# A change to a kernel

A Trainium2 kernel in raw Bass. Each change is traced through the code before it is run; then its result is given, and at the end why.

## The inputs

From the reference program:

~~~python
D_MODEL = 1024
BATCH = 1
SEQ = 512
DEPTH = 1
DEC_BATCH = 8
DEC_SEQ = 1
PAST_LEN = 2048
PAGE_SIZE = 128
HEAD_DIM = 64
N_HEADS = 8
N_KV_HEADS = 2
GROUP = N_HEADS // N_KV_HEADS
ATTN_WIDTH = N_HEADS * HEAD_DIM
KV_WIDTH = N_KV_HEADS * HEAD_DIM
POOL_WIDTH = D_MODEL - ATTN_WIDTH
POOL_WINDOWS = (2, 4, 8, 16)
POOL_GROUP = POOL_WIDTH // len(POOL_WINDOWS)
POOL_BUF = max(POOL_WINDOWS) - 1
IN_WIDTH = ATTN_WIDTH + 2 * KV_WIDTH + POOL_WIDTH
WINDOW = 128
ATTN_BLOCK = 128
N_BUCKETS = 32
MAX_EXACT = 16
REL_MAX_DIST = 128
N_EXPERTS = 32
TOP_K = 4
D_FF = D_MODEL
SWIGLU_LIMIT = 7.0
SWIGLU_ALPHA = 1.702
MOE_BLOCK = 128
EPS = 1e-6
NEG_INF = -1e30
kernel_name = "hybrid_swa_pool_moe_adaln_step"
_drawn_inputs = setup_inputs
def setup_inputs(seed: int = 0) -> dict:
    key = jax.random.key(seed)
    ks = jax.random.split(key, 26)
    def nrm(k, shape, scale):
        return jax.random.normal(k, shape, jnp.float32) * scale
    W_BUF = min(WINDOW, PAST_LEN)
    D = D_MODEL
    return {
        'x_prompt': nrm(ks[0], (BATCH, SEQ, D), 1.0),
        'x_sample': nrm(ks[1], (DEC_BATCH, DEC_SEQ, D), 1.0),
        'cache_k': nrm(ks[2], (DEPTH, DEC_BATCH, W_BUF, N_KV_HEADS, HEAD_DIM), 1.0),
        'cache_v': nrm(ks[3], (DEPTH, DEC_BATCH, W_BUF, N_KV_HEADS, HEAD_DIM), 1.0),
        'state_pool': nrm(ks[4], (DEPTH, DEC_BATCH, POOL_BUF, POOL_WIDTH), 1.0),
        'c_prompt': nrm(ks[5], (BATCH, D), 1.0),
        'c_sample': nrm(ks[6], (DEC_BATCH, D), 1.0),
        'rel_bias': nrm(ks[7], (N_BUCKETS, N_HEADS), 0.5),
        'norm_mix': 1.0 + nrm(ks[8], (DEPTH, D), 0.1),
        'w_ada': nrm(ks[9], (DEPTH, D, 6 * D), D ** -0.5),
        'b_ada': nrm(ks[10], (DEPTH, 6 * D), 0.02),
        'w_in': nrm(ks[11], (DEPTH, D, IN_WIDTH), D ** -0.5),
        'q_norm': 1.0 + nrm(ks[12], (DEPTH, HEAD_DIM), 0.1),
        'k_norm': 1.0 + nrm(ks[13], (DEPTH, HEAD_DIM), 0.1),
        'sinks': nrm(ks[14], (DEPTH, N_HEADS), 1.0),
        'w_pool': nrm(ks[15], (DEPTH, len(POOL_WINDOWS), POOL_GROUP, POOL_GROUP), POOL_GROUP ** -0.5),
        'pool_scale': 0.5 + nrm(ks[16], (DEPTH, POOL_WIDTH), 0.1),
        'w_out': nrm(ks[17], (DEPTH, D, D), D ** -0.5),
        'norm_ffn': 1.0 + nrm(ks[18], (DEPTH, D), 0.1),
        'w_router': nrm(ks[19], (DEPTH, D, N_EXPERTS), D ** -0.5),
        'b_router': nrm(ks[20], (DEPTH, N_EXPERTS), 0.01),
        'w1': nrm(ks[21], (DEPTH, N_EXPERTS, D, 2 * D_FF), D ** -0.5),
        'b1': nrm(ks[22], (DEPTH, N_EXPERTS, 2 * D_FF), 0.01),
        'w2': nrm(ks[23], (DEPTH, N_EXPERTS, D_FF, D), D_FF ** -0.5),
        'b2': nrm(ks[24], (DEPTH, N_EXPERTS, D), 0.01),
    }
def setup_inputs(seed=0):
    import zlib
    import numpy as np
    out = dict(_drawn_inputs(seed))
    spreads = {}
    factors = {'b1': 8.0, 'b2': 8.0}
    for name, (base, spread) in spreads.items():
        noise = np.random.default_rng([zlib.crc32(name.encode()), seed]).standard_normal(out[name].shape)
        drawn = base * np.exp(spread * noise) if base else spread * noise
        out[name] = __import__('jax').numpy.asarray(drawn.astype(out[name].dtype))
    for name, factor in factors.items():
        out[name] = (out[name] * factor).astype(out[name].dtype)
    return out
~~~

## The kernel

This version passes the check below. Parts that the changes do not touch are left out, as marked.

~~~python
from contextlib import ExitStack
import numpy as np
import concourse.bass as bass
from concourse import mybir
from concourse.alu_op_type import AluOpType as ALU
ACT = mybir.ActivationFunctionType
AX_X = mybir.AxisListType.X
F32, F32R, BF16, I32, U32 = (mybir.dt.float32, mybir.dt.float32r, mybir.dt.bfloat16, mybir.dt.int32,
                             mybir.dt.uint32)
P = 128
D = 1024
SEQ, NS = 512, 8
TOK = SEQ + NS
HD, NH, NKV, GROUP = 64, 8, 2, 4
# ... lines 15 to 20 left out
TP = SEQ // P
TT = TP + 1
ROWS = [P] * TP + [NS]
TURN = [0, 1, 2, TP, 3]
KC = D // P
LINE = 3 * P - 1
# ... lines 27 to 42 left out
N_ROWS = 3 * NE + 352
# ... lines 44 to 68 left out
for after, unit in zip(FREED, LOADS[RING:]):
# ... lines 70 to 87 left out
    total, at = [0] * RING, {}
    for unit in LOADS:
        total[SLOT[unit]] += 16 * unit_dmas(*unit)
        at[unit] = total[SLOT[unit]]
# ... lines 92 to 103 left out
def build(nc, i, o):
    m = Record()
    m.i, m.o = i, o
    with ExitStack() as ctx:
# ... lines 108 to 114 left out
        def at(name, shape, dt, offset):
            return nc.alloc_sbuf_tensor_at(name, shape, dt, offset=offset)
# ... lines 117 to 121 left out
        m.bank = [ctx.enter_context(nc.psum_tensor(f"bank{b}", [P, 512], F32)) for b in range(8)]
        m.ident = small("ident", [P, P])
# ... lines 124 to 128 left out
        m.vecsT = small("vecsT", [P, 12])
        m.modT = small("modT", [P, 16, 9])
        m.g1T = small("g1T", [P, KC, 9])
# ... lines 132 to 139 left out
        m.den = small("den", [P, NH])
        m.rden = small("rden", [P, NH])
        m.sinks_bc = small("sinks_bc", [P, NH])
# ... lines 143 to 150 left out
        m.bias64 = small("bias64", [64, P + 1])
# ... lines 152 to 164 left out
        m.w_in = at("w_in_sb", [P, KC, IN_W], F32, wproj0)
        m.w_out = at("w_out_sb", [P, KC, D], F32, wproj0)
        m.Kc = at("Kc", [P, NS, P], F32, raw0 + 6 * SLOT_B)
        m.relrep = at("relrep", [NE + 1, NH], F32, raw0 + 6 * SLOT_B)
        m.Vc = at("Vc", [P, NS, P], F32, raw0 + 6 * SLOT_B + 4096)
        H0 = raw0 + UNITS * SLOT_B
# ... lines 171 to 176 left out
        m.line = at("line", [NH, LINE], F32, raw0 + 4 * SLOT_B)
        m.late_rows = at("late_rows", [9, 4 * D], F32, raw0 + 4 * SLOT_B)
        m.crow = at("crow", [9, D], F32, raw0 + 4 * SLOT_B + 12288)
        m.ada_more = [at(f"ada_more{n}", [P, 2048], F32, H0 + place) for n, place in enumerate((81216, 89600, 41216))]
        m.bada_01 = at("bada_01", [9, 2 * D], F32, H0 + 68928)
        m.xs = at("xs", [P, TT, D], F32, H0)
        m.hT = at("hT", [P, KC, TOK], F32, H0 + 20480)
# ... lines 184 to 188 left out
        m.U = at("U", [P, 4, BUF + SEQ], F32, H0 + 52160)
        m.Us = at("Us", [P, 4, NS], F32, H0 + 60608)
        m.xn = at("xn", [P, 2, D], F32, H0 + 60736)
        m.bias = at("bias", [P, NH, 2 * P], F32, H0 + 60736)
        m.gm_s = at("gm_s", [NS, D], F32, H0 + 60736)
        m.g2_s = at("g2_s", [NS, D], F32, H0 + 64832)
        m.bb = at("bb", [NE, 3 * D], F32, H0 + 68928)
# ... lines 196 to 202 stand in the diff
        m.sT = at("sT", [P, 64], F32, H0 + 77120)
        m.P64 = at("P64", [64, P], F32, H0 + 77376)
        m.PTs = at("PTs", [P, 64], F32, H0 + 77888)
        m.attn = at("attn", [P, NH * HD], F32, H0 + 81216)
# ... lines 207 to 209 left out
        m.la = at("la", [P, BUF + SEQ], F32, H0 + 83264)
        m.lb = at("lb", [P, BUF + SEQ], F32, H0 + 85376)
        m.dT = at("dT", [P, SEQ], F32, H0 + 87488)
# ... lines 213 to 218 left out
        m.mrow = at("mrow", [9, 2, 512], F32, H0 + 101888)
        m.ulast = at("ulast", [BUF, PW], F32, H0 + 101888)
        m.uslast = at("uslast", [NS, PW], F32, H0 + 81216)
        m.w_router = at("w_router_sb", [P, KC, NE], F32, H0 + 87488)
        m.oh_s = at("oh_s_sb", [NE + 1, P + 1], F32, H0 + 105984)
        m.relb = at("relb", [NE + 1, NH], F32, H0 + 106528)
        m.rel64 = at("rel64", [NE + 1, NS, NH], F32, H0 + 106560)
# ... lines 226 to 261 left out
        m.rows = et("rows_sb", [P, N_ROWS])
# ... lines 263 to 322 left out
def head(nc, m):
    i, o, bank, sem = m.i, m.o, m.bank, m.sem
# ... lines 325 to 331 left out
    s.mt_tr = signal("mt_tr")
    s.modT_ready = signal("modT_ready")
    s.us_rows = signal("us_rows")
    s.zs_ready = signal("zs_ready")
# ... lines 336 to 343 left out
    win_in = [signal(f"win_in{n}") for n in range(4)]
# ... lines 345 to 351 left out
    s.vecs_ready = signal("vecs_ready")
# ... lines 353 to 360 left out
    s.xT_act = signal("xT_act")
    s.xT_dve = signal("xT_dve")
    s.ada_used = signal("ada_used")
    s.h_ready = signal("h_ready")
    s.rel_ready = signal("rel_ready")
    s.line_tr = signal("line_tr")
    s.line_ready = signal("line_ready")
    s.skew_out = signal("skew_out")
    s.bias_in = signal("bias_in")
    s.bias64_tr = signal("bias64_tr")
    s.bias64_ready = signal("bias64_ready")
    s.bb_hi_done = signal("bb_hi_done")
    s.bb_lo_done = signal("bb_lo_done")
    s.bb_out = signal("bb_out")
    s.z_ready = signal("z_ready")
    s.sq_ready = signal("sq_ready")
    s.vt_ready = signal("vt_ready")
# ... lines 378 to 381 left out
    s.qk_ready = signal("qk_ready")
# ... lines 383 to 387 left out
    s.Us_ready = signal("Us_ready")
# ... lines 389 to 424 left out
    s.mr_ready = signal("mr_ready")
# ... lines 426 to 459 left out
    ADA = 24
    CHUNKS = ADA // 2
    WHOLE = 8
    BB_ALL = 10 * 16
# ... lines 464 to 466 left out
    def ada_unit(n):
        a = ada_place(n)
# ... lines 469 to 475 stand in the diff
        if (p, u) in EARLY:
            raw, landed = m.early[p, u][:], m.early_in
        else:
            raw, landed = m.raw[:, SLOT[p, u], :], m.raw_in[SLOT[p, u]]
        if (p, u) == LAST_UNIT:
            f = 2 * (u - W1_UNITS)
            rows = w2[ds(e), f * P:(f + 2) * P, :].rearrange("e (p k) n -> p (e k) n", k=2)
            sp.dma_start(raw[:, 0:D], rows[:, 0, :]).then_inc(landed, 16)
            sp.dma_start(raw[:, D:2 * D], rows[:, 1, :]).then_inc(m.early_in, 16)
# ... lines 485 to 499 left out
    with nc.Block() as block:
        @block.sync
        def _(sp):
            sp.dma_start(m.crow[0:NS, :], i["c_sample"]).then_inc(s.c_in, 16)
            sp.dma_start(m.crow[NS:NS + 1, :], i["c_prompt"]).then_inc(s.c_in, 16)
            def load_x(t):
# ... lines 506 to 512 stand in the diff
                src = i["w_ada"][0, half * 512:(half + 1) * 512, c * 512:(c + 1) * 512]
                sp.dma_start(ada_unit(n).rearrange("p (k n) -> p k n", k=4),
                             src.rearrange("(k p) n -> p k n", p=P)).then_inc(ada_in[ada_place(n)], 16)
# ... lines 516 to 531 stand in the diff
                    sp.wait_ge(s.skew_out, 16)
                    sp.dma_start(m.late_rows[:], i["b_ada"][0:1, 2 * D:6 * D].to_broadcast([9, 4 * D])
                                 ).then_inc(s.bada_in, 16)
                if n in (12, 14, 16, 18):
                    if n == 12:
                        sp.wait_ge(s.z_ready, TT)
# ... lines 538 to 544 left out
            sp.wait_ge(s.bb_out, BB_ALL)
            sp.wait_ge(s.mod_out, 3 * 16)
            def load_bc(k, dst):
                sp.dma_start(dst[:], m.modd[k, NS:NS + 1, :].to_broadcast([P, D])).then_inc(s.bc_in, 16)
            sp.wait_ge(s.ada_used, ADA)
# ... lines 550 to 560 left out
            sp.wait_ge(s.bias64_tr, 1)
# ... lines 562 to 567 left out
            def store_rows(t):
                n = TURN.index(t)
                sp.wait_ge(s.h2_ready, n + 1)
                sp.dma_start(m.h2d[tok(t), :], m.h2[0:ROWS[t], n % 2, :]).then_inc(h2_free[n % 2], 16)
                sp.dma_start(y_rows(o, t), m.xs[0:ROWS[t], t, :]).then_inc(m.x1_out, 16)
# ... lines 573 to 587 left out
        def _(gp):
            gp.memset(m.ident[:], 0.0).then_inc(s.pad_ready, 1)
# ... lines 590 to 594 left out
            for dst, src in ((m.relb[0:NE, :], i["rel_bias"]),
# ... lines 596 to 600 left out
                gp.dma_start(dst, src).then_inc(s.small_in, 16)
# ... lines 602 to 611 left out
            for n in range(4):
                gp.wait_ge(win_in[n], 16)
            gp.wait_ge(s.mr_ready, WHOLE // 2)
            gp.dma_start(m.bb[:, 0:2 * D], i["b1"][0]).then_inc(s.bb_in, 16)
            gp.dma_start(m.bb[:, 2 * D:3 * D], i["b2"][0]).then_inc(s.bb_in, 16)
            for dst, src in ((m.sinks_bc[:], i["sinks"].to_broadcast([P, NH])),
# ... lines 618 to 622 left out
                gp.dma_start(dst, src).then_inc(s.small_in, 16)
            gp.dma_start(m.yd[tok(TP), :], m.zero[0:NS, :]).then_inc(s.zero_out, 16)
# ... lines 625 to 627 left out
            gp.wait_ge(s.line_ready, 1)
            gp.dma_start(m.skew.rearrange("h (p n) -> h p n", n=LINE),
                         m.line[:].unsqueeze(1).to_broadcast([NH, P, LINE])).then_inc(s.skew_out, 16)
# ... lines 631 to 638 left out
            rows = m.bd.rearrange("e (s l) c -> e s l c", l=2)
            gp.dma_start(rows[:, :, 0, :], m.bb_hi[:].rearrange("e (s c) -> e s c", c=512)).then_inc(s.bb_out, 16)
            gp.dma_start(rows[:, :, 1, :], m.bb_lo[:].rearrange("e (s c) -> e s c", c=512)).then_inc(s.bb_out, 16)
            for l, part in enumerate((m.bb_hi, m.bb_lo)):
                up, down = part[:, 0:2 * D], part[:, 2 * D:3 * D].rearrange("e (q c) -> e q c", c=256)
                of = m.bd_32.rearrange("e (a q l) c -> e a l q c", a=2, l=2)[:, :, l]
                for sec in range(2):
                    cols = slice(256 * sec, 256 * sec + 256)
                    gp.dma_start(of[:, 0, :, cols], up[:, D * sec:D * sec + D].rearrange("e (q c) -> e q c", c=256)
                                 ).then_inc(s.bb_out, 16)
                    gp.dma_start(of[:, 1, :, cols], down).then_inc(s.bb_out, 16)
            gp.wait_ge(s.bb_out, BB_ALL)
            gp.dma_start(m.nf[:], i["norm_ffn"].to_broadcast([9, D])).then_inc(s.nf_in, 16)
            gp.wait_ge(s.kv_in, 32)
            gp.wait_ge(s.qk_ready, TT)
            gp.wait_ge(s.vt_ready, TT)
# ... lines 655 to 660 left out
            gp.wait_ge(s.us_rows, 2)
            gp.dma_start(su[:, BUF - 1], m.uslast[:]).then_inc(s.new_out, 16)
# ... lines 663 to 665 left out
            for g, w in enumerate(WINDOWS):
# ... lines 667 to 669 left out
                while step < w:
                    dst = (m.la, m.lb)[k % 2]
# ... lines 672 to 716 left out
            gp.dma_start(m.rows[:], i["rows"].to_broadcast([P, N_ROWS])).then_inc(s.rows_in, 16)
# ... lines 718 to 721 left out
            for v, dst in ((0, m.gm_s), (2, m.g2_s), (1, m.s2_s)):
                gp.dma_start(dst[:], m.modd[v, 0:NS, :]).then_inc(s.bcs_in, 16)
# ... lines 724 to 729 left out
            for n, t in enumerate(TURN[:3]):
                R = ROWS[t]
# ... lines 732 to 744 left out
            gp.wait_ge(s.bb_out, BB_ALL)
        @block.scalar
        def _(act):
# ... lines 748 to 752 left out
            def norm_x(t):
                R = ROWS[t]
# ... lines 755 to 768 left out
            def take_x(t):
                act.wait_ge(s.x_tr, 2 * t + 1)
                R = ROWS[t]
                nc.scalar.copy(m.hT[:, 0:4, tok(t)],
                               bank[0][:].rearrange("p (k n) -> p k n", k=4)[:, :, 0:R]).then_inc(s.xT_act, 1)
# ... lines 774 to 778 left out
            act.wait_ge(s.ada_used, WHOLE)
            act.wait_ge(s.mr_ready, WHOLE // 2)
            act.wait_ge(s.bb_in, 32)
            nc.scalar.copy(m.bb_hi[:], m.bb[:]).then_inc(s.bb_hi_done, 1)
            def take_qT(t):
                act.wait_ge(s.qk_tr, t + 1)
                if not t:
                    act.wait_ge(s.zero_out, 16)
# ... lines 787 to 805 stand in the diff
                nc.scalar.activation(m.sq[0:R, 512:640], zk[0:R, 0:KVW], ACT.Square).then_inc(s.sq_ready, 1)
                nc.scalar.copy(m.vt[0:R, t, :], zk[0:R, KVW:2 * KVW]).then_inc(s.vt_ready, 1)
                act.wait_ge(s.hss_ready, t + 1)
                if t:
                    act.wait_ge(s.qk_ready, t)
# ... lines 811 to 815 left out
            for g in range(4):
# ... lines 817 to 819 left out
                nc.scalar.copy(m.U[:, g, BUF:], bank[4 + g][:]).then_inc(s.U_ready, 1)
            def exps(t, heads):
# ... lines 822 to 825 left out
                c0 = 0 if t else P
                for h in heads:
                    row = m.Pb[t % 2][:, h, c0:]
                    e = nc.scalar.activation(row, row, ACT.Exp, bias=m.negm[:, h:h + 1], accum_out=m.den[:, h:h + 1])
                    if h % 2:
                        e.then_inc(s.p_ready, 1)
                if heads[-1] == NH - 1:
                    nc.scalar.activation(m.esink[:], m.esink[:], ACT.Exp).then_inc(s.e_ready, 1)
            def take_PT(t, pairs):
                for j in pairs:
# ... lines 836 to 838 left out
                    if t:
                        nc.scalar.copy(m.PT[:, j % 2, :], bank[j % 2][:]).then_inc(s.pt_ev, 1)
                    else:
                        nc.scalar.copy(m.PT[:, j % 2, :].rearrange("p (a b n) -> p a b n", a=2, b=2)[:, :, 1, :],
                                       bank[j % 2][:].rearrange("p (a b n) -> p a b n", a=2, b=2)[:, :, 1, :]
                                       ).then_inc(s.pt_ev, 1)
            def take_attn(t):
                act.wait_ge(s.at_tr, t + 1)
                nc.scalar.copy(m.mixT[:, 0:4, tok(t)],
                               bank[3][:].rearrange("p (k n) -> p k n", k=4)).then_inc(s.at_ev, 1)
            exps(0, range(NH))
            for t in range(TP):
# ... lines 851 to 857 left out
                if t < TP - 1:
                    exps(t + 1, range(4 if t else 0, NH))
                act.wait_ge(s.pm_ready, t + 1)
                nc.scalar.activation(m.mixT[:, 4 + t, 0:SEQ], bank[4][:], ACT.Copy,
                                     scale=m.vecsT[:, 8 + t:9 + t]).then_inc(s.pm_done, 1)
            take_attn(TP - 1)
            act.wait_ge(s.pms_ready, 1)
            for g in range(4):
                nc.scalar.activation(m.mixT[:, 4 + g, SEQ:TOK], bank[2][:, g * NS:(g + 1) * NS], ACT.Copy,
                                     scale=m.vecsT[:, 8 + g:9 + g]).then_inc(s.pms_done, 1)
# ... lines 868 to 877 left out
            def take_h2T(t):
                n = TURN.index(t)
                for half in range(2):
# ... lines 881 to 883 left out
                    nc.scalar.copy(m.h2T[:, 4 * half:4 * half + 4, 0:ROWS[t]],
                                   bank[half][:].rearrange("p (k n) -> p k n", k=4)[:, :, 0:ROWS[t]]
                                   ).then_inc(s.h2T_ready, 1)
            def store_rows(t):
                n = TURN.index(t)
                act.wait_ge(s.h2_ready, n + 1)
                act.dma_start(m.h2d[tok(t), :], m.h2[0:ROWS[t], n % 2, :]).then_inc(h2_free[n % 2], 16)
                act.dma_start(y_rows(o, t), m.xs[0:ROWS[t], t, :]).then_inc(m.x1_last, 16)
            def gate_exps(t):
                R = ROWS[t]
# ... lines 894 to 930 left out
        def _(v):
            steps = [0]
            def step(ins):
                ins.then_inc(s.vector_step, 1)
                steps[0] += 1
                v.wait_ge(s.vector_step, steps[0])
            v.memset(m.eps[:], EPS).then_inc(s.eps_ready, 1)
            v.wait_ge(s.vecs_tr, 1)
# ... lines 939 to 951 stand in the diff
                    added = v.tensor_tensor(row, row, ada_bank[c][32 * q:32 * q + 9, :], ALU.add)
                if c in (8, 9):
                    step(added)
                    v.wait_ge(s.nf_in, 16)
                    added = v.scalar_tensor_tensor(row, row, 1.0, m.nf[:, c % 2 * 512:c % 2 * 512 + 512], ALU.add,
                                                   ALU.mult)
                added.then_inc(s.mr_ready, 1)
            for t in range(TT):
                R = ROWS[t]
                v.wait_ge(s.rms_ready, t + 1)
                v.reciprocal(m.rstd[0:R, t:t + 1], m.rstd[0:R, t:t + 1]).then_inc(s.rstd_ready, 1)
                if t:
                    v.wait_ge(s.x_tr, 2 * t)
                    v.tensor_copy(m.hT[:, 4:8, tok(t - 1)],
                                  bank[1][:].rearrange("p (k n) -> p k n", k=4)).then_inc(s.xT_dve, 1)
                if t in (2, TP):
                    mod_row(t // 2 - 1)
            v.wait_ge(s.x_tr, 2 * TT)
            v.tensor_copy(m.hT[:, 4:8, tok(TP)],
                          bank[1][:].rearrange("p (k n) -> p k n", k=4)[:, :, 0:NS]).then_inc(s.xT_dve, 1)
# ... lines 972 to 998 stand in the diff
                v.wait_ge(s.qk_tr, t + 1)
# ... lines 1000 to 1008 stand in the diff
                v.tensor_reduce(m.hss[0:R, :], m.sq[0:R, :].rearrange("p (h d) -> p h d", d=HD), AX_X,
                                ALU.add).then_inc(s.hss_ready, 1)
# ... lines 1011 to 1015 left out
                v.tensor_tensor(m.qn[0:R, :].rearrange("p (h d) -> p h d", d=HD),
                                zq[0:R, :].rearrange("p (h d) -> p h d", d=HD),
                                m.hrs[0:R, 0:NH].unsqueeze(2).to_broadcast([R, NH, HD]), ALU.mult)
                keys = m.kn[0:R, t // TP, :].rearrange("p (g d) -> p g d", d=HD)
                v.tensor_tensor(keys, zk[0:R, 0:KVW].rearrange("p (g d) -> p g d", d=HD),
                                m.hrs[0:R, NH:].unsqueeze(2).to_broadcast([R, NKV, HD]), ALU.mult).then_inc(s.kn_raw, 1)
                v.wait_ge(s.kn_raw, 2 * t + 1)
                v.tensor_tensor(m.qn[0:R, :].rearrange("p (h d) -> p h d", d=HD),
                                m.qn[0:R, :].rearrange("p (h d) -> p h d", d=HD),
                                m.qn_bc[0:R, :].unsqueeze(1).to_broadcast([R, NH, HD]), ALU.mult)
                v.tensor_tensor(keys, keys, m.kn_bc[0:R, :].unsqueeze(1).to_broadcast([R, NKV, HD]),
                                ALU.mult).then_inc(s.kn_raw, 1)
                v.wait_ge(s.kn_raw, 2 * t + 2)
                v.tensor_copy(m.kd[0:R, :, 0, :], keys)
                v.tensor_copy(m.kd[0:R, :, 1, :], keys).then_inc(s.qk_ready, 1)
                if t:
# ... lines 1032 to 1038 stand in the diff
            v.wait_ge(s.spT_ready, 1)
            for g, w in enumerate(WINDOWS):
                step(v.tensor_reduce(m.dTs[:, g, :], m.spT[:, g, :, BUF + 1 - w:], AX_X, ALU.add))
            v.wait_ge(s.Us_ready, 1)
            step(v.tensor_tensor(m.dTs[:], m.dTs[:], m.Us[:], ALU.add))
            for g, w in enumerate(WINDOWS):
                v.scalar_tensor_tensor(m.dTs[:, g, :], m.dTs[:, g, :], 1.0 / w, m.Us[:, g, :], ALU.mult,
                                       ALU.subtract).then_inc(s.dTs_ready, 1)
            def scores(t):
                c0 = 0 if t else P
                if not t:
                    v.wait_ge(s.bias_in, NH * 16)
                for j in range(4):
                    v.wait_ge(s.sc_ready, 4 * t + j + 1)
                    g, odd = j // 2, j % 2
                    heads = slice(4 * g + odd, 4 * g + odd + 3, 2)
                    if t >= 2:
                        v.wait_ge(s.pt_tr, 4 * (t - 2) + 2 * g + 2)
                    v.scalar_tensor_tensor(m.Pb[t % 2][:, heads, c0:],
                                           bank[4 + j][:].rearrange("p (a n) -> p a n", a=2)[:, :, c0:],
                                           HD ** -0.5, m.bias[:, heads, c0:], ALU.mult,
                                           ALU.add).then_inc(s.sc_used, 1)
            def maxima(t):
                c0 = 0 if t else P
                v.wait_ge(s.sc_used, 4 * t + 4)
                step(v.tensor_reduce(m.m8[:], m.Pb[t % 2][:, :, c0:], AX_X, ALU.max))
# ... lines 1065 to 1073 left out
            def normed(t):
# ... lines 1075 to 1081 left out
                v.tensor_tensor(m.attn[:].rearrange("p (h d) -> p h d", d=HD),
                                bank[3][:].rearrange("p (h d) -> p h d", d=HD),
                                m.rden[:].unsqueeze(2).to_broadcast([P, NH, HD]), ALU.mult).then_inc(s.attn_ready, 1)
            v.wait_ge(s.bb_out, BB_ALL)
# ... lines 1086 to 1089 left out
            for t in range(TP):
# ... lines 1091 to 1093 left out
                mod_row(2 * t + 4)
# ... lines 1095 to 1103 left out
            for g in range(NKV):
                for q in range(GROUP):
                    src = 64 * (q % 2)
                    v.tensor_copy(m.qsT[64 * g:64 * g + 64, g, :, q],
                                  m.qT[src:src + 64, 2 * g + q // 2, SEQ:TOK]).then_inc(s.qs_ready, 1)
            v.wait_ge(s.ur_tr, 1)
            v.tensor_copy(m.ulast[:], bank[0][0:BUF, :]).then_inc(s.ur_ready, 1)
            def sample_softmax():
                v.wait_ge(s.s_tr, 1)
                v.wait_ge(s.bias64_ready, 1)
# ... lines 1114 to 1116 left out
                v.tensor_tensor(m.s64[:, 0:1], m.s64[:, 0:1], m.bias64[:, P:P + 1], ALU.max).then_inc(s.s_step, 1)
                v.wait_ge(s.s_step, 1)
                v.tensor_scalar(m.s64[:, 1:2], m.s64[:, 0:1], -1.0, None, ALU.mult).then_inc(s.s_step, 1)
                v.tensor_tensor(m.s64[:, 3:4], m.bias64[:, P:P + 1], m.s64[:, 0:1], ALU.subtract).then_inc(s.s_step, 1)
# ... lines 1121 to 1157 left out
            def mixed(t):
# ... lines 1159 to 1167 left out
                for a in range(parts):
                    cs = slice(D // parts * a, D // parts * (a + 1))
# ... lines 1170 to 1207 left out
        def _(pe):
            mm, tr = nc.tensor.matmul, nc.tensor.transpose
            pe.wait_ge(s.ident_ready, 1)
            pe.wait_ge(s.vecs_in, 2 * 16)
            tr(bank[7][:, 0:12], m.vrow[:], m.ident[0:12, 0:12]).then_inc(s.vecs_tr, 1)
            pe.wait_ge(s.c_act, 1)
            for k in range(KC):
                last = tr(bank[6][:, 9 * k:9 * k + 9], m.crow[:, k * P:(k + 1) * P], m.ident[0:9, 0:9])
# ... lines 1216 to 1224 stand in the diff
                for k in range(4):
                    last = mm(ada_bank[c][32 * k:32 * k + 9, :], m.cT[:, 4 * half + k, :],
                              ada_unit(n)[:, k * 512:(k + 1) * 512], start=half == 0, stop=half == 1)
                last.then_inc(s.ada_used, 1)
            def turn_x(t):
                R = ROWS[t]
                pe.wait_ge(s.xn_ready, t + 1)
                for half in range(2):
                    if t:
                        pe.wait_ge((s.xT_act, s.xT_dve)[half], t)
                    for k in range(4):
                        c = 4 * half + k
# ... lines 1237 to 1260 stand in the diff
                R = ROWS[t]
                pe.wait_ge(s.qk_ready, t + 1)
                if t:
                    pe.wait_ge(s.qT_ready, t)
                    pe.wait_ge(s.kT_ready, t)
                else:
                    pe.wait_ge(s.xT_act, TT)
                    pe.wait_ge(s.xT_dve, TT)
                for c in range(4):
                    tr(bank[0][:, c * P:c * P + R], m.qn[0:R, c * P:(c + 1) * P], m.ident[0:R, 0:R])
                for g in range(NKV):
# ... lines 1272 to 1316 stand in the diff
                last.then_inc(s.u_ready, 1)
# ... lines 1318 to 1324 stand in the diff
            for g in range(4):
                last = tr(bank[0][:, g * 120:(g + 1) * 120], m.sp[:, g * P:(g + 1) * P], m.ident[0:120, 0:120])
            last.then_inc(s.sp_tr, 1)
            def score(t, banks=range(4)):
                c0 = 0 if t else P
                pe.wait_ge(s.qT_ready, t + 1)
                pe.wait_ge(s.kT_ready, t + 1)
                for g in range(2):
                    pair = [j for j in banks if j // 2 == g]
                    for j in pair:
# ... lines 1335 to 1340 left out
                        if j == 3 and t >= 2:
                            pe.wait_ge(s.mr_ready, 2 * t + 2)
                    for a in range(2):
                        for j in pair:
                            half = slice(64 * (j % 2), 64 * (j % 2) + 64)
                            last = mm(bank[4 + j][:, a * 256 + c0:a * 256 + 256], m.qT[half, 2 * g + a, tok(t)],
                                      m.kT[half, g, t * P - P + c0:t * P + P], start=True, stop=True)
                            if a:
                                last.then_inc(s.sc_ready, 1)
            def turn_P(t, j):
# ... lines 1351 to 1356 left out
                for a in range(2):
                    for kb in range(0 if t else 1, 2):
                        last = tr(bank[j % 2][:, (2 * a + kb) * P:(2 * a + kb + 1) * P],
                                  m.Pb[t % 2][:, 2 * j + a, kb * P:(kb + 1) * P], m.ident[:])
                last.then_inc(s.pt_tr, 1)
            def values(t, j):
                pe.wait_ge(s.pt_ev, 4 * t + j + 1)
                if not j:
                    if t:
                        pe.wait_ge(s.at_ev, t)
                    else:
                        pe.wait_ge(s.Us_ready, 1)
# ... lines 1369 to 1423 left out
            def sample_scores():
                pe.wait_ge(s.dTs_ready, 4)
                pe.wait_ge(s.mr_ready, CHUNKS)
# ... lines 1427 to 1430 left out
                pe.wait_ge(s.qs_ready, NH)
# ... lines 1432 to 1498 left out
            tr(bank[3][0:64, 0:P], m.sT[:], m.ident[:]).then_inc(s.s_tr, 1)
            mix_out(1, 5, KC)
            pe.wait_ge(s.s_norm, 1)
            tr(bank[3][:, 0:64], m.P64[:], m.ident[0:64, 0:64]).then_inc(s.s_ptr, 1)
# ... lines 1503 to 1533 left out
def experts(nc, m):
    bank, i, o = m.bank, m.i, m.o
# ... lines 1536 to 1560 left out
    def tok(t):
        return slice(t * P, t * P + ROWS[t])
# ... lines 1563 to 1574 left out
    def gate_up(c, h, at=(0, 1)):
# ... lines 1576 to 1603 left out
    def g_columns(c):
# ... lines 1605 to 1607 left out
        for q in range(max(n, 2)):
            rows = slice(0, P) if n == 1 else slice(q * P // n, (q + 1) * P // n)
# ... lines 1610 to 1621 left out
    with nc.Block() as block:
        @block.sync
        def _(sp):
# ... lines 1625 to 1654 left out
            sp.dma_start(m.yfs[:], quarters(m.yd[tok(TP), :])).then_inc(y_in, 16)
# ... lines 1656 to 1659 left out
        def _(gp):
            limit = {n: gp.to_reg(TOK * n - 1) for n in (1, 2, 4)}
            y_limit = {n: gp.to_reg(SEQ * n - 1) for n in (1, 2, 4)}
            def load_bias(e, buf, c):
                rows, table = (16, m.bd_32) if c == "D" else (12, m.bd)
# ... lines 1665 to 1751 left out
            def one(x):
# ... lines 1753 to 1773 left out
                for rows, cols, g in g_columns("B"):
                    gp.tensor_tensor(m.ostg[rows, cols], m.ost[rows, cols], g, ALU.mult).then_inc(wide_scaled, 1)
# ... lines 1776 to 1787 left out
        def _(act):
            def take_x(c, g, buf, before, split):
# ... lines 1790 to 1792 left out
                nc.scalar.copy(to[:, k:k + n, :].rearrange("p k n -> p (k n)"), bank[6][:, 0:n * P]).then_inc(x_ev, 1)
# ... lines 1794 to 1906 left out
        def _(v):
            steps = [0]
            def step(ins):
                ins.then_inc(rank_step, 1)
                steps[0] += 1
                v.wait_ge(rank_step, steps[0])
            def row(at, n):
                return m.rows[:, at:at + n]
            def one_hot(p):
# ... lines 1916 to 1924 left out
                if parts == 1:
                    v.tensor_tensor(m.oh[:, :, 0:n], at.unsqueeze(2).to_broadcast([P, TT, n]),
                                    slot.unsqueeze(1).to_broadcast([P, TT, n]), ALU.is_equal).then_inc(oh_ready, 1)
# ... lines 1928 to 2083 left out
            v.tensor_reduce(m.slot_gate[:, 0, 0:1], bank[6][:, 8:11].unsqueeze(1), AX_X, ALU.add).then_inc(gates_ready, 1)
# ... lines 2085 to 2161 left out
        def _(pe):
            tr = nc.tensor.transpose
            def mm(out, lhsT, rhs, start=False, stop=False):
                return nc.tensor.matmul(out, lhsT, rhs, start=start, stop=stop, skip_group_check=True)
# ... lines 2166 to 2422 left out
def constants():
    bucket = distance_bucket()
    line = np.zeros((NE + 1, 3 * P), np.float32)
# ... lines 2426 to 2434 left out
    rows = np.zeros((1, N_ROWS), np.float32)
# ... lines 2436 to 2450 left out
    for sec in range(3):
        for half in range(2):
            row = 4 * sec + 2 * half
            sel_row[row:row + 2, 2 * sec + half] = 1.0
            sel[row:row + 2, sec, 64 * half:64 * half + 64] = 1.0
    for q in range(4):
        for down in range(2):
            row = 8 * down + 2 * q
# ... lines 2459 to 2475 left out
~~~

## The check

Each version is built for the chip and then run in the instruction-level simulator with its race detector on. The run must end, and the outputs must be finite and agree with the reference within bounds. A version can fail by a data race, a semaphore race, a deadlock, NaN or inf, wrong values, a read of memory that it has not written, or a refusal by the build. The simulator fills memory that was never written with NaN and refuses most reads of bytes that still belong to an earlier tile.

## Change 1, to the kernel above

~~~diff
--- before.py
+++ after.py
@@ -196,7 +196,7 @@
         m.bb_lo = at("bb_lo", [NE, 3 * D], F32R, H0 + 68928)
         m.Pb = (at("Pb_even", [P, NH, 2 * P], F32, H0 + 68928),
                 at("Pb_odd", [P, NH, 2 * P], F32, raw0 + (UNITS - 1) * SLOT_B))
-        m.zs = at("zs", [NS, 768], F32, H0 + 68928)
+        m.zs = at("zs", [NS, 768], F32, H0 + 101888)
         m.KcT = at("KcT", [P, NS, P], F32, H0 + 78144)
         m.h2 = at("h2", [P, 2, D], F32, H0 + 68928)
         m.PT = at("PT", [P, 2, 512], F32, H0 + 77120)
@@ -469,7 +469,14 @@
         return m.raw[:, a, :] if a < ADA_SLOTS else m.ada_more[a - ADA_SLOTS][:]
     def ada_landed(n):
         return 16 * (1 + sum(ada_place(k) == ada_place(n) for k in range(n)))
-    ada_bank = [bank[2 + c % 2] if c < 4 else bank[2 + 5 * (c % 2)] for c in range(CHUNKS)]
+    FIRST = (0, 2, 1, 3)
+    ada_bank = [bank[(2, 1, 3, 1)[c]] if c < 4 else bank[2 + 5 * (c % 2)] for c in range(CHUNKS)]
+    def chunk_of(n):
+        return FIRST[n // 2] if n < WHOLE else n // 2
+    def z_q(t):
+        return bank[4 + t][:]
+    def z_kv(t):
+        return bank[2 + t % 2][:, 256 * (t // 2):256 * (t // 2) + 256]
     def tok(t):
         return slice(t * P, t * P + ROWS[t])
     def load_unit(sp, e, p, u):
@@ -506,7 +513,7 @@
                 src = i["x_prompt"][0, tok(t), :] if t < TP else i["x_sample"].rearrange("b t d -> (b t) d")
                 sp.dma_start(m.xs[0:ROWS[t], t, :], src).then_inc(x_in[t], 16)
             def load_ada(n):
-                c, half = n // 2, n % 2
+                c, half = chunk_of(n), n % 2
                 earlier = [k for k in range(n) if ada_place(k) == ada_place(n)]
                 if earlier:
                     sp.wait_ge(s.ada_used, earlier[-1] + 1)
@@ -516,16 +523,20 @@
             def store_mod(k):
                 sp.wait_ge(s.mr_ready, 2 * k + 6)
                 sp.dma_start(m.modd[k], m.late_rows[:, k * D:(k + 1) * D]).then_inc(s.mod_out, 16)
-            for t in range(TT):
-                load_ada(t)
-                load_x(t)
-            load_ada(TT)
-            for n in range(TT + 1, WHOLE):
-                load_ada(n)
-            for n in range(4):
+            def load_w_in(n):
                 sp.dma_start(m.w_in[:, 2 * n:2 * n + 2, :],
                              i["w_in"][0, 2 * n * P:(2 * n + 2) * P, :].rearrange("(k p) n -> p k n", p=P)
                              ).then_inc(win_in[n], 16)
+            for n, rows in enumerate(((0,), (1,), (2, 3), (TP,))):
+                for t in rows:
+                    load_x(t)
+                load_ada(n)
+            load_w_in(0)
+            load_w_in(1)
+            for n in range(4, WHOLE):
+                load_ada(n)
+            load_w_in(2)
+            load_w_in(3)
             for n in range(WHOLE, ADA):
                 load_ada(n)
                 if n == WHOLE + 2:
@@ -787,19 +798,18 @@
                 nc.scalar.copy(m.qT[:, :, tok(t)],
                                bank[0][:].rearrange("p (k n) -> p k n", k=4)[:, :, 0:ROWS[t]]).then_inc(s.qT_ready, 1)
             def take_sample_rows():
-                act.wait_ge(s.bb_out, BB_ALL)
                 for g, c0, c1, dst in ((0, 0, 320, m.zs[:, 0:320]), (1, 0, 320, m.zs[:, 320:640]),
                                        (2, 0, 128, m.zs[:, 640:768])):
-                    nc.scalar.copy(dst, bank[3][32 * g:32 * g + NS, c0:c1]).then_inc(s.zs_ready, 1)
-                nc.scalar.copy(m.uslast[:, 0:192], bank[3][64:64 + NS, 128:320]).then_inc(s.us_rows, 1)
-                nc.scalar.copy(m.uslast[:, 192:512], bank[3][96:96 + NS, 0:320]).then_inc(s.us_rows, 1)
+                    nc.scalar.copy(dst, bank[2][32 * g:32 * g + NS, c0:c1]).then_inc(s.zs_ready, 1)
+                nc.scalar.copy(m.uslast[:, 0:192], bank[2][64:64 + NS, 128:320]).then_inc(s.us_rows, 1)
+                nc.scalar.copy(m.uslast[:, 192:512], bank[2][96:96 + NS, 0:320]).then_inc(s.us_rows, 1)
                 act.wait_ge(s.zs_ready, 3)
             for t in range(TT):
-                R, zq, zk = ROWS[t], bank[4 + 2 * (t % 2)], bank[5 + 2 * (t % 2)]
+                R = ROWS[t]
                 act.wait_ge(s.z_ready, t + 1)
                 if t == TP:
                     take_sample_rows()
-                    zq, zk = m.zs[:, 0:512], m.zs[:, 512:768]
+                zq, zk = (z_q(t), z_kv(t)) if t < TP else (m.zs[:, 0:512], m.zs[:, 512:768])
                 if t:
                     act.wait_ge(s.hss_ready, t)
                 nc.scalar.activation(m.sq[0:R, 0:512], zq[0:R, :], ACT.Square).then_inc(s.sq_ready, 1)
@@ -939,13 +949,14 @@
             v.tensor_copy(m.vecsT[:], bank[7][:, 0:12]).then_inc(s.vecs_ready, 1)
             v.wait_ge(s.c_tr, 1)
             v.tensor_copy(m.cT[:].rearrange("p k n -> p (k n)"), bank[6][:, 0:72]).then_inc(s.cT_ready, 1)
-            def mod_row(c):
-                v.wait_ge(s.ada_used, 2 * c + 2)
+            def mod_row(n):
+                c = chunk_of(2 * n)
+                v.wait_ge(s.ada_used, 2 * n + 2)
                 v.wait_ge(s.bada_in, 16 if c < 4 else 32)
-                if c in (2, 3):
-                    v.wait_ge(s.mt_tr, c - 1)
+                if n in (2, 3):
+                    v.wait_ge(s.mt_tr, n - 1)
                 shift = m.bada_01[:, c * 512:c * 512 + 512] if c < 4 else m.late_rows[:, (c - 4) * 512:(c - 3) * 512]
-                row = m.mrow[:, c % 2, :] if c < 4 else shift
+                row = m.mrow[:, n % 2, :] if c < 4 else shift
                 added = v.tensor_tensor(row, ada_bank[c][0:9, :], shift, ALU.add)
                 for q in range(1, 4):
                     step(added)
@@ -972,27 +983,32 @@
             v.wait_ge(s.small_in, 7 * 16)
             v.wait_ge(s.pad_ready, 2)
             v.tensor_copy(m.relrep[:], m.relb[:]).then_inc(s.rel_ready, 1)
+            def modulate(half):
+                ks = slice(4 * half, 4 * half + 4)
+                v.wait_ge(s.mt_tr, 2 * half + 2)
+                v.tensor_copy(m.modT[:].rearrange("p (s h b) n -> p s h (b n)", s=2, h=2)[:, :, half, :],
+                              bank[(7, 0)[half]][:, 0:144].rearrange("p (s h n) -> p s h n", s=2, h=2)[:, :, half, :]
+                              ).then_inc(s.modT_ready, 1)
+                v.wait_ge(s.modT_ready, half + 1)
+                v.wait_ge(s.vecs_ready, 1)
+                step(v.scalar_tensor_tensor(m.g1T[:, ks, :], m.modT[:, 8 + 4 * half:12 + 4 * half, :], 1.0,
+                                            m.vecsT[:, ks].unsqueeze(2).to_broadcast([P, 4, 9]), ALU.add, ALU.mult))
+                v.wait_ge(s.xT_act, TT)
+                v.wait_ge(s.xT_dve, TT)
+                for k in range(4 * half, 4 * half + 4):
+                    v.tensor_scalar(m.hT[:, k, 0:SEQ], m.hT[:, k, 0:SEQ], m.g1T[:, k, 8:9], m.modT[:, k, 8:9],
+                                    ALU.mult, ALU.add).then_inc(s.h_ready, 1)
+            modulate(0)
+            v.wait_ge(s.line_tr, 1)
+            v.tensor_copy(m.line[:], bank[6][0:NH, 0:LINE]).then_inc(s.line_ready, 1)
+            v.wait_ge(s.bias64_tr, 1)
+            v.tensor_copy(m.bias64[:], bank[6][0:64, 0:P + 1]).then_inc(s.bias64_ready, 1)
             mod_row(2)
             mod_row(3)
-            v.wait_ge(s.mt_tr, 4)
-            v.tensor_copy(m.modT[:].rearrange("p c n -> p (c n)"), bank[7][:, 0:144]).then_inc(s.modT_ready, 1)
-            v.wait_ge(s.modT_ready, 1)
-            v.wait_ge(s.vecs_ready, 1)
-            step(v.scalar_tensor_tensor(m.g1T[:], m.modT[:, 8:16, :], 1.0,
-                                        m.vecsT[:, 0:8].unsqueeze(2).to_broadcast([P, 8, 9]), ALU.add, ALU.mult))
-            v.wait_ge(s.xT_act, TT)
-            v.wait_ge(s.xT_dve, TT)
-            for k in range(KC):
-                v.tensor_scalar(m.hT[:, k, 0:SEQ], m.hT[:, k, 0:SEQ], m.g1T[:, k, 8:9], m.modT[:, k, 8:9],
-                                ALU.mult, ALU.add).then_inc(s.h_ready, 1)
-                if k == 1:
-                    v.wait_ge(s.line_tr, 1)
-                    v.tensor_copy(m.line[:], bank[6][0:NH, 0:LINE]).then_inc(s.line_ready, 1)
+            modulate(1)
             step(v.tensor_tensor(m.hT[:, :, SEQ:TOK], m.hT[:, :, SEQ:TOK], m.g1T[:, :, 0:NS], ALU.mult))
             v.tensor_tensor(m.hT[:, :, SEQ:TOK], m.hT[:, :, SEQ:TOK], m.modT[:, 0:8, 0:NS],
                             ALU.add).then_inc(s.h_ready, 1)
-            v.wait_ge(s.bias64_tr, 1)
-            v.tensor_copy(m.bias64[:], bank[6][0:64, 0:P + 1]).then_inc(s.bias64_ready, 1)
             v.wait_ge(s.bb_hi_done, 1)
             v.tensor_tensor(m.bb_lo[:], m.bb[:], m.bb_hi[:].bitcast(F32), ALU.subtract).then_inc(s.bb_lo_done, 1)
             def take_kT(t):
@@ -1000,9 +1016,8 @@
                 v.tensor_copy(m.kT[:, :, tok(t)], bank[1][:, 0:2 * P].rearrange("p (k n) -> p k n", k=2)
                               [:, :, 0:ROWS[t]]).then_inc(s.kT_ready, 1)
             for t in range(TT):
-                R, zq, zk = ROWS[t], bank[4 + 2 * (t % 2)], bank[5 + 2 * (t % 2)]
-                if t == TP:
-                    zq, zk = m.zs[:, 0:512], m.zs[:, 512:768]
+                R = ROWS[t]
+                zq, zk = (z_q(t), z_kv(t)) if t < TP else (m.zs[:, 0:512], m.zs[:, 512:768])
                 v.wait_ge(s.sq_ready, 2 * t + 2)
                 if t:
                     v.wait_ge(s.hrs_ready, t)
@@ -1032,7 +1047,7 @@
                     take_kT(t - 1)
             take_kT(TP)
             v.wait_ge(s.us_tr, 1)
-            v.tensor_copy(m.Us[:].rearrange("p g n -> p (g n)"), bank[3][:, 0:4 * NS]).then_inc(s.Us_ready, 1)
+            v.tensor_copy(m.Us[:].rearrange("p g n -> p (g n)"), bank[2][:, 0:4 * NS]).then_inc(s.Us_ready, 1)
             v.wait_ge(s.sp_tr, 1)
             v.tensor_copy(m.spT[:].rearrange("p g b t -> p g (b t)"),
                           bank[0][:, 0:480].rearrange("p (g n) -> p g n", g=4)).then_inc(s.spT_ready, 1)
@@ -1216,9 +1231,13 @@
             last.then_inc(s.c_tr, 1)
             pe.wait_ge(s.cT_ready, 1)
             def ada(n):
-                c, half = n // 2, n % 2
+                c, half = chunk_of(n), n % 2
                 pe.wait_ge(ada_in[ada_place(n)], ada_landed(n))
-                if not half and c >= 2:
+                if n == 4:
+                    pe.wait_ge(s.xT_dve, TT)
+                if n == 6:
+                    pe.wait_ge(s.mr_ready, 3)
+                if not half and c >= 4:
                     pe.wait_ge(s.mr_ready, c - 1)
                 if not half and c >= 4 and c % 2:
                     pe.wait_ge(s.sc_used, 4 * min((c - 1) // 2, TP))
@@ -1237,24 +1256,21 @@
                         last = tr(bank[half][:, k * P:k * P + R], m.xn[0:R, t % 2, c * P:(c + 1) * P],
                                   m.ident[0:R, 0:R])
                     last.then_inc(s.x_tr, 1)
-            def turn_mod(c):
-                pe.wait_ge(s.mr_ready, c + 1)
+            def turn_mod(n):
+                c = chunk_of(2 * n)
+                pe.wait_ge(s.mr_ready, n + 1)
                 for b in range(4):
-                    last = tr(bank[7][:, (4 * c + b) * 9:(4 * c + b + 1) * 9], m.mrow[:, c % 2, b * P:(b + 1) * P],
-                              m.ident[0:9, 0:9])
+                    last = tr(bank[7 if n < 2 else 0][:, (4 * c + b) * 9:(4 * c + b + 1) * 9],
+                              m.mrow[:, n % 2, b * P:(b + 1) * P], m.ident[0:9, 0:9])
                 last.then_inc(s.mt_tr, 1)
             for t in range(TT):
-                ada(t)
-                if t == TP:
+                if t < TP:
+                    ada(t)
+                else:
                     pe.wait_ge(s.vecs_ready, 1)
                     turn_mod(0)
                 turn_x(t)
-            ada(TT)
-            turn_mod(1)
-            ada(6)
-            turn_mod(2)
-            ada(7)
-            turn_mod(3)
+            pe.wait_ge(s.rel_ready, 1)
             def bias_lines():
                 mm(bank[6][0:NH, 0:LINE], m.relrep[:], m.oh_line[:, 0:LINE], start=True, stop=True).then_inc(s.line_tr, 1)
             def turn_qk(t):
@@ -1272,45 +1288,57 @@
                     last = tr(bank[1][:, g * P:g * P + R], m.kd[0:R, g, :, :].rearrange("p a d -> p (a d)"),
                               m.ident[0:R, 0:R])
                 last.then_inc(s.qk_tr, 1)
-            pe.wait_ge(s.rel_ready, 1)
+            def project_kv(t, k):
+                return mm(z_kv(t), m.hT[:, k, tok(t)], m.w_in[:, k, 512:768], start=(k == 0 and t < 2),
+                          stop=(k == KC - 1), skip_group_check=True)
+            def project(t, half):
+                for k in range(4 * half, 4 * half + 4):
+                    if not t:
+                        if not k % 2:
+                            pe.wait_ge(win_in[k // 2], 16)
+                        pe.wait_ge(s.h_ready, k + 1)
+                    mm(z_q(t), m.hT[:, k, tok(t)], m.w_in[:, k, 0:512], start=(k == 0), stop=(k == KC - 1))
+                    if not half:
+                        project_kv(t, k)
+                if half:
+                    if t >= 2:
+                        pe.wait_ge(s.vt_ready, t - 1)
+                        pe.wait_ge(s.qk_ready, t - 1)
+                    for k in range(4, KC):
+                        last = project_kv(t, k)
+                    last.then_inc(s.z_ready, 1)
+            bias_lines()
+            turn_mod(1)
             pe.wait_ge(s.modT_ready, 1)
-            for t in range(TT):
-                R, b = ROWS[t], 4 + 2 * (t % 2)
-                if t == 1:
-                    pe.wait_ge(s.line_ready, 1)
-                    mm(bank[6][0:64, 0:P + 1], m.rel64[:].rearrange("p b h -> p (b h)"), m.oh_s[:], start=True,
-                       stop=True).then_inc(s.bias64_tr, 1)
-                    pe.wait_ge(s.bias64_ready, 1)
-                if t == TP:
-                    pe.wait_ge(s.h_ready, KC + 1)
-                if t == TP:
-                    pe.wait_ge(s.mr_ready, 4)
-                    for k in range(KC):
-                        for g in range(4):
-                            last = mm(bank[3][32 * g:32 * g + R, 0:320], m.hT[:, k, tok(t)],
-                                      m.w_in[:, k, 320 * g:320 * g + 320], start=(k == 0), stop=(k == KC - 1))
-                    last.then_inc(s.z_ready, 1)
-                    turn_qk(t - 1)
-                    continue
-                if t >= 2:
-                    pe.wait_ge(s.qk_ready, t - 1)
-                    pe.wait_ge(s.vt_ready, t - 1)
-                for k in range(KC):
-                    if not t:
-                        if not k:
-                            bias_lines()
-                        pe.wait_ge(win_in[k // 2], 16)
-                        pe.wait_ge(s.h_ready, k + 1)
-                    mm(bank[b][0:R, :], m.hT[:, k, tok(t)], m.w_in[:, k, 0:512], start=(k == 0), stop=(k == KC - 1))
-                    last = mm(bank[b + 1][0:R, 0:256], m.hT[:, k, tok(t)], m.w_in[:, k, 512:768], start=(k == 0),
-                              stop=(k == KC - 1))
-                last.then_inc(s.z_ready, 1)
+            project(0, 0)
+            pe.wait_ge(s.line_ready, 1)
+            mm(bank[6][0:64, 0:P + 1], m.rel64[:].rearrange("p b h -> p (b h)"), m.oh_s[:], start=True,
+               stop=True).then_inc(s.bias64_tr, 1)
+            ada(4)
+            ada(5)
+            project(1, 0)
+            turn_mod(2)
+            ada(6)
+            ada(7)
+            pe.wait_ge(s.bias64_ready, 1)
+            project(2, 0)
+            turn_mod(3)
+            project(3, 0)
+            for t in range(TP):
+                project(t, 1)
                 if t:
                     turn_qk(t - 1)
+            pe.wait_ge(s.h_ready, KC + 1)
+            pe.wait_ge(s.vt_ready, 3)
+            pe.wait_ge(s.qk_ready, 3)
+            for k in range(KC):
+                for g in range(4):
+                    last = mm(bank[2][32 * g:32 * g + NS, 0:320], m.hT[:, k, tok(TP)],
+                              m.w_in[:, k, 320 * g:320 * g + 320], start=(k == 0), stop=(k == KC - 1))
+            last.then_inc(s.z_ready, 1)
+            turn_qk(TP - 1)
             for g in range(4):
-                if not g % 2:
-                    pe.wait_ge(s.vt_ready, 3 + g // 2)
-                    pe.wait_ge(s.qk_ready, 3 + g // 2)
+                pe.wait_ge(s.qk_ready, g + 1)
                 for k in range(KC):
                     last = mm(bank[4 + g][:], m.w_in[:, k, 768 + g * P:768 + (g + 1) * P], m.hT[:, k, 0:SEQ],
                               start=(k == 0), stop=(k == KC - 1))
@@ -1318,7 +1346,7 @@
             turn_qk(TP)
             pe.wait_ge(s.us_rows, 2)
             for g in range(4):
-                last = tr(bank[3][:, g * NS:(g + 1) * NS], m.uslast[:, g * P:(g + 1) * P], m.ident[0:NS, 0:NS])
+                last = tr(bank[2][:, g * NS:(g + 1) * NS], m.uslast[:, g * P:(g + 1) * P], m.ident[0:NS, 0:NS])
             last.then_inc(s.us_tr, 1)
             pe.wait_ge(s.qT_ready, TT)
             pe.wait_ge(s.small_in, 12 * 16)
~~~

### Trace

1. The hunks, in order.
- `zs` moves from H0+68928 to H0+101888.
- `FIRST`, `chunk_of`; `ada_bank` for c<4 becomes banks 2,1,3,1; `z_q(t)` is bank 4+t, `z_kv(t)` is a 256-column half of bank 2 or 3.
- SP: `load_ada` uses `chunk_of`; the x, ada and `w_in` loads are reordered.
- ACT: the `bb_out` wait leaves `take_sample_rows`; sample rows come from bank 2; `z_q`, `z_kv`.
- DVE: `mod_row(n)`; `modulate(half)` reads banks 7 and 0; the `line` and `bias64` copies move up; `Us` comes from bank 2.
- PE: new waits in `ada`; `turn_mod` writes bank 7 or 0; `project` splits K in halves; the sample projection and `uslast` transposes go to bank 2; the pool projection waits on `qk_ready` only.

2. PE order after the x loop: `bias_lines`, `turn_mod(1)`, wait `modT_ready` 1, `project(0,0)`, bias64 matmul, `ada(4)`, `ada(5)`, `project(1,0)`, `turn_mod(2)`, `ada(6)`, `ada(7)`, `project(2,0)`, `turn_mod(3)`, `project(3,0)`, then the second halves. Chunks: n=0,1 give c=0 (bank 2); n=2,3 give c=2 (bank 3); n=4,5 give c=1 (bank 1); n=6,7 give c=3 (bank 1).

3. Is there a wait cycle? `mod_row(0)` at t=2 needs `ada_used` 2, given before `turn_x(1)`. `mod_row(1)` at t=4 needs `ada_used` 4 and `x_tr` 8, both given at PE's t=3. `modulate(0)` needs `mt_tr` 2 from `turn_mod(1)`, which needs `mr_ready` 2. The `line` copy follows `modulate(0)`, and PE waits `line_ready` after `project(0,0)`. `mod_row(2)` needs `ada_used` 6, after the bias64 matmul. `ada(6)` waits `mr_ready` 3 from `mod_row(2)`. `modulate(1)` needs `mt_tr` 4, issued before `project(0,1)` waits `h_ready` 5. Every wait has its increment upstream; no cycle among printed lines.

4. Banks 1, 0, 7, 6. `ada(4)` writes bank 1 after `xT_dve` 5; `ada(6)` rewrites it after `mr_ready` 3; `turn_qk(0)` comes after `turn_mod(3)`'s `mr_ready` 4. Bank 0: `turn_mod(2)` follows `h_ready` 1, which follows DVE's wait `xT_act` 5; `turn_qk(0)` follows `h_ready` 5, after the `modT` copy. Bank 7: `project(3,0)` follows `modT_ready` 1. Bank 6: `bias_lines` follows `cT_ready`, the bias64 matmul follows `line_ready`, and `project(2,0)` follows `bias64_ready`. Each reuse has its wait.

5. `modulate` indices. Bank 7 holds c=0 at columns 0:36 and c=2 at 72:108. The view `s h n` of 0:144 with h=0 reads 0:36 and 72:108. Bank 0 holds c=1 at 36:72 and c=3 at 108:144, which is h=1. Destination rows are s·8+h·4+b, so shift sits at 0:8 and scale at 8:16. Only written columns are read.

6. Shared kv banks. t=0 writes bank 2 columns 0:256, t=2 writes 256:512; t=1 and t=3 share bank 3. `start=(k == 0 and t < 2)` sets the first flag only on the first matmul in each bank. The Trainium skill, PSUM — Partial Sum Buffer, states that this idiom works for disjoint columns: the later group finds its bits clear and overwrites. The page warns that engines collide per bank and quadrant even on disjoint columns. ACT and DVE read `z_kv(0)` after `z_ready` 1; PE's next bank 2 write is `project(2,1)`, behind `vt_ready` 1 and `qk_ready` 1. For t=3 the waits are 2 and 2, covering tile 1. First writes to banks 2 and 3 follow `mr_ready` 2. ACT against DVE in bank 2: DVE reads tile 0 before `qk_ready` 1, ACT reads tile 2 after `z_ready` 3. The sample matmuls wait `vt_ready` 3 and `qk_ready` 3 and start each quadrant afresh. Within one tile, the `vt` copy against DVE's key read depends on the waits around `hrs_ready`, in lines left out.

7. Pool projection into bank 4+g now waits only `qk_ready` g+1. ACT's read of `z_q(g)` is the Square, which increments `sq_ready`; DVE waits `sq_ready` 2g+2 before `qk_ready` g+1. The `vt` copy no longer touches banks 4 to 7, so dropping `vt_ready` costs nothing.

8. `zs` is 768×4 = 3072 bytes, H0+101888 to 104960, below `oh_s` at 105984. It overlaps `mrow` (4096 bytes) and `ulast` (2048 bytes). `mrow`'s last reader is `turn_mod(3)`, earlier on PE than the `z_ready` 5 increment that ACT waits for; matmuls complete in program order by the Trainium skill, TensorE: Matmul & The Clock Gate. `ulast` is written by DVE after its own tile-4 reads of `zs` and after `sq_ready` 10. The `vt` copy of `zs` precedes ACT's later increments. The `mrow` slots n%2 are guarded by `mt_tr` n−1.

9. What else did `act.wait_ge(s.bb_out, BB_ALL)` cover? `uslast` at H0+81216 lies just past `bb` (68928+12288 = 81216) and on `ada_more[0]`. Its use by units is set by `ada_place`, left out; the old wait had no link to `ada_used` beyond the early units, since `bb_out` descends from `mr_ready` 4. Later users of the `bb` bytes: `Pb_even` is written by DVE after its own `bb_out` wait; `PT` (77120) is written by ACT after `pt_tr`, downstream of `scores`; SP waits `bb_out` itself. The address of `bb_hi` is left out, as are those of `sq`, `qn`, `qT`; tiles 0 to 2 used those before the removed wait.

10. The `bb` load against `bada_01` (H0+68928): GpSimd waits `mr_ready` 4, which is `mod_row(3)`, still the last reader. `bb_hi` precedes ACT's tile loop and needs only `ada_used` 8, `mr_ready` 4, `bb_in`; DVE's `bb_hi_done` wait precedes its tile loop, and none of these needs `z_ready`.

11. `line` is now copied earlier, before `ada_used` 6. It sits at raw0+4·SLOT_B, with `crow` and `late_rows`. Could units 4 to 7 occupy that slot? `crow` and `late_rows` live there across the ada stream, and `ada_more` adds three places outside the ring; `ada_place` and `ADA_SLOTS` are left out. `late_rows` loads after `skew_out`. `relrep` is read by `bias_lines` after `rel_ready`, a wait kept.

12. SP. `load_ada(n)` waits `ada_used` for reused places; units 0 to 3 need no `w_in`. `project(0,0)` needs `win_in` 0,1, issued before `load_ada(4)`. `load_ada(7)` can need at most `ada_used` 7, which needs no `win_in` 2,3. `win_in[k//2]` is waited at even k only, which covers the odd k. `h_ready` counts 4+4+1 = 9 = KC+1. `project(1..3,0)` use k<4, covered by `h_ready` 4.

13. Late chunks: `mod_row(2*t+4)` has n=c, so `chunk_of(2n)` = n. `ada(8)` writes bank 2 after `mr_ready` 3; its position is left out, and `values` and `Us_ready` order bank 3. Bank 2 now holds `Us` until `Us_ready`, while `ada(8)` is ordered only if it follows a wait downstream of that copy. `sp_tr` and `score(0)` follow no such wait; `sc_used` 1 does follow it in DVE order. `ada(8)` has c=4, even, so it skips the `sc_used` wait. The call site is left out. If it follows `score(0)` directly, it races with the `Us` copy; if it follows `turn_P` or `values(0,0)`, it is ordered.

14. No printed line gives a certain fault. The open points rest on omitted lines: `ada(8)` against the `Us` read of bank 2, then `line` against the ring. Among printed accesses the riskiest is the shared kv bank, closed by `pe.wait_ge(s.vt_ready, t - 1)`, `pe.wait_ge(s.qk_ready, t - 1)` and the single start flag. The version is expected to pass, with a bank 2 race the likeliest alternative.

Verdict before the run: it passes the check (chance of passing: 57 in 100).

### Result

The version passed the check. It also gave the right result on a Trainium2 chip.

## Why change 1 passed

A near version failed with a data race:

~~~text
PsumBankConflict: PSUM bank conflict (core 0): Activation READ(bank2) and the earlier PE WRITE(bank2) both use PSUM bank 2, partitions 0-31, and nothing orders them: the earlier instruction is PE instruction #147 and engine Activation is only synchronized with PE instructions through #139.
Prior Instruction I-1651 :  PE Matmult out=[dt.float32@bank2_set+256:[[512, 128], [1, 256]]] in=[dt.float32@w_in_sb_80_set+9472:[[10240, 128], [1, 256]], dt.float32@hT_98_set+3768:[[4160, 128], [1, 128]]] start_tensor_calc=False stop_tensor_calc=True tile_size=(128, 128) tile_position=(0, 0)  update:S[z_ready]++1
[cut]
~~~

From that version to this one (the hunks that bear on the fault; 2 others are left out):

~~~diff
--- before.py
+++ after.py
@@ -477,5 +477,5 @@
         return bank[4 + t][:]
     def z_kv(t):
-        return bank[2 + t // 2][:, 256 * (t % 2):256 * (t % 2) + 256]
+        return bank[2 + t % 2][:, 256 * (t // 2):256 * (t // 2) + 256]
     def tok(t):
         return slice(t * P, t * P + ROWS[t])
@@ -1290,4 +1289,7 @@
                               m.ident[0:R, 0:R])
                 last.then_inc(s.qk_tr, 1)
+            def project_kv(t, k):
+                return mm(z_kv(t), m.hT[:, k, tok(t)], m.w_in[:, k, 512:768], start=(k == 0 and t < 2),
+                          stop=(k == KC - 1), skip_group_check=True)
             def project(t, half):
                 for k in range(4 * half, 4 * half + 4):
@@ -1297,7 +1299,12 @@
                         pe.wait_ge(s.h_ready, k + 1)
                     mm(z_q(t), m.hT[:, k, tok(t)], m.w_in[:, k, 0:512], start=(k == 0), stop=(k == KC - 1))
-                    last = mm(z_kv(t), m.hT[:, k, tok(t)], m.w_in[:, k, 512:768], start=(k == 0 and not t % 2),
-                              stop=(k == KC - 1), skip_group_check=True)
+                    if not half:
+                        project_kv(t, k)
                 if half:
+                    if t >= 2:
+                        pe.wait_ge(s.vt_ready, t - 1)
+                        pe.wait_ge(s.qk_ready, t - 1)
+                    for k in range(4, KC):
+                        last = project_kv(t, k)
                     last.then_inc(s.z_ready, 1)
             bias_lines()
@@ -1323,6 +1330,6 @@
                     turn_qk(t - 1)
             pe.wait_ge(s.h_ready, KC + 1)
-            pe.wait_ge(s.vt_ready, 2)
-            pe.wait_ge(s.qk_ready, 2)
+            pe.wait_ge(s.vt_ready, 3)
+            pe.wait_ge(s.qk_ready, 3)
             for k in range(KC):
                 for g in range(4):
~~~

The tightest place is the pair of k/v tiles sharing one PSUM bank. The Trainium skill, PSUM — Partial Sum Buffer, gives the rule: two engines collide on a bank and quadrant even at disjoint columns.

The near version used `bank[2 + t // 2]`, so tiles 0 and 1 shared bank 2. After `z_ready` 1 ACT read columns 0:256, while `project(1, 1)` wrote columns 256:512 with no wait between them. The message names that writer: I-1651, `bank2_set+256`, `hT_98_set+3768` (7·520+128, so k=7, tile 1), which increments `z_ready`. ACT was synchronized through #139 and the writer is #147; the difference of 8 equals 4 k-steps of 2 matmuls. The reader is likely tile 0's Square or `vt` copy of `zk`.

Here `bank[2 + t % 2]` pairs tiles 0 and 2, and 1 and 3. The second-half `project_kv` calls for t ≥ 2 stand behind `pe.wait_ge(s.vt_ready, t - 1)` and `pe.wait_ge(s.qk_ready, t - 1)`, which cover the reads of tile t−2. All first halves are issued before `z_ready` 1. Tile 2 is now the last reader of bank 2, so the sample matmuls wait for 3 instead of 2. `start=(k == 0 and t < 2)` leaves one start per bank. The chip run was also right.

The trace in hindsight. Step 6 decided it: it cited the bank collision rule and closed the shared banks with the `t - 1` waits, the waits for 3 and the single start flag. Steps 6 (`hrs_ready`), 9 (`ada_place`, `bb_hi`), 11 (`ada_place`, `ADA_SLOTS`) and 13 (the call site of `ada(8)`) rested on left-out lines. The race detector's pass settles them for the simulator: no race of `ada(8)` with the `Us` copy out of bank 2, none of `line` with the ada units, none from the dropped `bb_out` wait.

To carry over. When two matmul outputs are packed into halves of one PSUM bank, list for each half the engine reads and check that every later matmul into the other half waits for them. Recount the waits of the bank's next user against whichever tile now reads it last.
